# A change to a kernel

A Trainium2 kernel in Tile. Each change is traced through the code before it is run; then its result is given, and at the end why.

## The inputs

From the reference program:

~~~python
D_MODEL = 1024
BATCH = 1
SEQ = 512
DEPTH = 1
CHUNK = 64
RMS_EPS = 1e-6
N_BRANCHES = 3
GLA_HEADS = 4
GLA_DK = 128
GLA_DV = 128
GLA_GATE_RANK = 16
GLA_GATE_NORM = 16.0
GLA_KEY_W = GLA_HEADS * GLA_DK
GLA_VAL_W = GLA_HEADS * GLA_DV
ATT_HEADS = 8
ATT_HD = 64
ATT_W = ATT_HEADS * ATT_HD
ATT_LEFT_CHUNKS = 8
REL_MAX = 256
REL_SIZE = REL_MAX + CHUNK
GDN_HEADS = 4
GDN_DK = 128
GDN_DV = 128
GDN_KEY_W = GDN_HEADS * GDN_DK
GDN_VAL_W = GDN_HEADS * GDN_DV
GDN_CONV_CH = 2 * GDN_KEY_W + GDN_VAL_W
CONV_W = 4
FFN_HIDDEN = -(-(8 * D_MODEL) // (3 * 256)) * 256
IN_WIDTHS = (GLA_KEY_W, GLA_KEY_W, GLA_VAL_W, GLA_VAL_W, GLA_GATE_RANK,
             ATT_W, ATT_W, ATT_W,
             GDN_KEY_W, GDN_KEY_W, GDN_VAL_W, GDN_VAL_W, GDN_HEADS, GDN_HEADS,
             N_BRANCHES * D_MODEL)
IN_W = sum(IN_WIDTHS)
kernel_name = 'hybrid_gla_chunkattn_gdn_block'
F32 = jnp.float32
_first_inputs = setup_inputs
_narrow_inputs = setup_inputs
~~~

The reference program's inputs, by name, type and shape:

~~~text
x: float32 [1, 512, 1024]
mix_norm_g: float32 [1, 1024]
w_in: float32 [1, 1024, 8728]
gla_w_gate_up: float32 [1, 16, 512]
gla_b_gate: float32 [1, 512]
gla_norm_g: float32 [1, 128]
att_rel_bias: float32 [1, 8, 320]
gdn_conv_w: float32 [1, 4, 1536]
gdn_a_log: float32 [1, 4]
gdn_dt_bias: float32 [1, 4]
gdn_norm_g: float32 [1, 128]
w_branch_gla: float32 [1, 512, 1024]
w_branch_att: float32 [1, 512, 1024]
w_branch_gdn: float32 [1, 512, 1024]
w_out: float32 [1, 1024, 1024]
ffn_norm_g: float32 [1, 1024]
w_ffn_in: float32 [1, 1024, 5632]
w_ffn_out: float32 [1, 2816, 1024]
final_norm_g: float32 [1024]
~~~

## The kernel

This version passes the check below. Parts that the changes do not touch are left out, as marked.

~~~python
from contextlib import ExitStack
import numpy as np
import concourse.bass as bass
from concourse import mybir
F32 = mybir.dt.float32
F32R = mybir.dt.float32r
U32 = mybir.dt.uint32
AF = mybir.ActivationFunctionType
ALU = mybir.AluOpType
AX = mybir.AxisListType
PSUM = bass.MemoryType.PSUM
DRAM = bass.MemoryType.DRAM
P = 128
S = 512
D = 1024
KT = D // P
NT = S // P
H = 4
AH = 8
FH = 2816
FT = FH // P
EPS = 1e-6
NEG = -1e30
NU, ND, NTMP = 25, 16, 6
HP = 10000
LNEXP = "natural_log_exp_and_others"
C_BG, C_GLAG, C_GDNG, C_CONV, C_SGN, C_DT, C_AL, NPAR = 0, 4, 5, 6, 54, 55, 56, 57
def trunk(ctx, tc, a, out, dbg=None):
    nc = tc.nc
    dbg = dbg or {}
    def tap(name, ap):
        if name in dbg:
            nc.sync.dma_start(dbg[name], ap)
    cp = ctx.enter_context(tc.tile_pool(name="cp", bufs=1))
    wp = ctx.enter_context(tc.tile_pool(name="wp", bufs=3))
    up = ctx.enter_context(tc.tile_pool(name="up", bufs=NU))
    dp = ctx.enter_context(tc.tile_pool(name="dp", bufs=ND))
    tp = ctx.enter_context(tc.tile_pool(name="tp", bufs=NTMP))
    op = ctx.enter_context(tc.tile_pool(name="op", bufs=4))
    xp_ = ctx.enter_context(tc.tile_pool(name="xp", bufs=2))
    hp = ctx.enter_context(tc.tile_pool(name="hp", bufs=4))
    st = ctx.enter_context(tc.tile_pool(name="st", bufs=1))
    pb = ctx.enter_context(tc.tile_pool(name="pb", bufs=3, space=PSUM))
    pq = ctx.enter_context(tc.tile_pool(name="pq", bufs=5, space=PSUM))
    dr = ctx.enter_context(tc.tile_pool(name="dr", bufs=1, space=DRAM))
    cnt = [0]
    def nm(s):
        cnt[0] += 1
        return f"{s}_{cnt[0]}"
    def U(s, dt=F32):
        return up.tile([P, 512], dt, tag="u", name=nm(s))
    def DT(s, dt=F32):
        return dp.tile([P, 512], dt, tag="d", name=nm(s))
    def TT(s, dt=F32):
        return tp.tile([P, 512], dt, tag="t", name=nm(s))
    def XT_(s, tag, dt=F32):
        return xp_.tile([P, 512], dt, tag=tag, name=nm(s))
    def BIG(s):
        return pb.tile([P, 512], F32, tag="pb", name=nm(s))
    def SM(s):
        return pq.tile([P, 512], F32, tag="pq", name=nm(s))
    def h4(t):
        return t.rearrange("p (h n) -> p h n", n=128)
    V, A, G, T = nc.vector, nc.scalar, nc.gpsimd, nc.tensor
    def neg_abs(o, x):
        V.scalar_tensor_tensor(o, x, -1.0, x, op0=ALU.mult, op1=ALU.min)
    cst = cp.tile([P, 8 * P], F32, name="cst")
    nc.sync.dma_start(cst[:, 0:P], a["cst"][:, 0:P])
    ident = cst[:, 0:P]
    par = cp.tile([P, NPAR], F32, name="par")
    eps = cp.tile([P, 1], F32, name="eps")
    G.memset(eps, EPS)
    one = cp.tile([P, 1], F32, name="one")
    G.memset(one, 1.0)
    def bc_row(i):
        t = wp.tile([P, D], F32, tag="w", name=nm("gb"))
        src = a["gn"]
        nc.sync.dma_start(t, bass.AP(tensor=src.tensor, offset=src.offset + i * D, ap=[[0, P], [1, D]]))
        return t
    def load_w(src, n=1024):
        with tc.high_priority(offset=HP):
            raw = wp.tile([P, n], F32, tag="w", name=nm("w"))
            dst = raw if len(src.shape) == 2 else raw.rearrange("p (k c) -> p k c", c=src.shape[2])
            nc.sync.dma_start(dst, src)
            hi = wp.tile([P, n], F32R, tag="wh", name=nm("wh"), bufs=3)
            A.copy(hi, raw)
            lo = wp.tile([P, n], F32R, tag="wl", name=nm("wl"), bufs=3)
            V.tensor_tensor(lo, raw, hi.bitcast(F32), op=ALU.subtract)
        return hi, lo
    def mm3(ps, lh, ll, rh, rl, first, last):
        T.matmul(ps, lh, rh, start=first, stop=False)
        T.matmul(ps, lh, rl, start=False, stop=False)
        T.matmul(ps, ll, rh, start=False, stop=last)
    def preload(after):
        with tc.high_priority():
            p = A.preload_act_table_set(LNEXP)
        if after is not None:
            tc.add_manual_dep(p.ins, after.ins.name,
                              mybir.DependencyInfo(mybir.DependencyClass.NoSync, mybir.DependencyReason.DATA),
                              reason="act tables")
    def rsqrt(y, v):
        n = y.shape[1:]
        t = st.tile([P, 16], F32, tag="nw", name=nm("nw"), bufs=4)
        t = t[:, 0:int(np.prod(n))]
        if len(n) == 2:
            t = t.rearrange("p (a b) -> p a b", b=n[1])
        A.activation(t, v, AF.Ln)
        A.activation(y, t, AF.Exp, scale=-0.5)
        V.tensor_tensor(t, y, y, op=ALU.mult)
        V.tensor_tensor(t, t, v, op=ALU.mult)
        V.tensor_scalar(t, t, -0.5, 1.5, op0=ALU.mult, op1=ALU.add)
        V.tensor_tensor(y, y, t, op=ALU.mult)
    def rms_factor(xs):
        ss = st.tile([P, 2], F32, tag="ss", name=nm("ss"), bufs=4)
        for n in range(2):
            sq = TT("sq")
            A.activation(sq, xs[n], AF.Square, accum_out=ss[:, n:n + 1])
        V.tensor_tensor(ss[:, 0:1], ss[:, 0:1], ss[:, 1:2], op=ALU.add)
        V.tensor_scalar(ss[:, 0:1], ss[:, 0:1], 1.0 / D, EPS, op0=ALU.mult, op1=ALU.add)
        rsqrt(ss[:, 1:2], ss[:, 0:1])
        return ss[:, 1:2]
    def norm_T(xs, t, gb, hhi, hlo):
        rs = rms_factor(xs)
        for n in range(2):
            xn = TT("xn")
            V.scalar_tensor_tensor(xn, xs[n], rs, gb[:, 512 * n:512 * n + 512], op0=ALU.mult, op1=ALU.mult)
            ps = SM("nT")
            for k in range(4):
                T.transpose(ps[:, k * P:(k + 1) * P], xn[:, k * P:(k + 1) * P], ident)
            ph = h4(ps)
            A.copy(hhi[n][:, :, t * P:(t + 1) * P], ph)
            V.tensor_tensor(hlo[n][:, :, t * P:(t + 1) * P], ph,
                            hhi[n][:, :, t * P:(t + 1) * P].bitcast(F32), op=ALU.subtract)
    class HT:
        def __init__(self, s):
            self.h = [hp.tile([P, 4, S], F32R, tag="hT", name=nm(s + "h")) for _ in range(2)]
            self.l = [hp.tile([P, 4, S], F32R, tag="hT", name=nm(s + "l")) for _ in range(2)]
        def hi(self, k, sl=slice(None)):
            return self.h[k // 4][:, k % 4, sl]
        def lo(self, k, sl=slice(None)):
            return self.l[k // 4][:, k % 4, sl]
    preload(None)
    hT = HT("hT")
    xts = []
    for t in range(NT):
        xt = wp.tile([P, D], F32, tag="w", name=nm("x"))
# ... lines 147 to 151 left out
    smask = cp.tile([P, S], F32, name="smask")
    G.memset(smask, 1.0)
    G.memset(smask.rearrange("p (c n) -> p c n", n=P)[:, :, 0:1], 0.0)
    def pcol(i, sl=slice(None)):
        return par[sl, i:i + 1]
    def cs(c):
        return slice(c * P, (c + 1) * P)
    def bcn(t):
        return t.unsqueeze(2).to_broadcast([P, 4, P])
    def proj_T(src):
        wh, wl = load_w(src)
        ps = BIG("pj")
        for k in range(KT):
            mm3(ps, wh[:, cs(k)], wl[:, cs(k)], hT.hi(k), hT.lo(k), k == 0, k == KT - 1)
        return ps
    def proj_nat(i):
        outs = [U("val") for _ in range(NT)]
        for nh in range(2):
            w = [load_w(a["wv"][i, nh, kh]) for kh in range(2)]
            for tt in range(2):
                ps = BIG("pv")
                for t2 in range(2):
                    t = 2 * tt + t2
                    reg = ps[:, 256 * t2:256 * t2 + 256]
                    for k in range(KT):
                        wh, wl = w[k // 4]
                        r = slice((k % 4) * 256, (k % 4) * 256 + 256)
                        mm3(reg, hT.hi(k, cs(t)), hT.lo(k, cs(t)), wh[:, r], wl[:, r], k == 0, k == KT - 1)
                for t2 in range(2):
                    A.copy(outs[2 * tt + t2][:, 256 * nh:256 * nh + 256], ps[:, 256 * t2:256 * t2 + 256])
        return outs
    def gate_proj(base, s):
        r = []
        for i in range(2):
            z = op.tile([P, 2, S], F32, tag="o", name=nm(s))
            for h in range(2):
                ps = proj_T(a["wb"][base + 2 * i + h])
                A.copy(z[:, h, :], ps)
            preload(A.activation(z, z, AF.Silu))
            r += [z[:, 0, :], z[:, 1, :]]
        return r
    GQ, GK, GV, GZ, LR, LK, LQ, AQ, AK, MG = 0, 4, 8, 12, 16, 20, 24, 28, 32, 36
    gq, gk, gv = [], [], []
    for base, dst, cc in ((GK, gk, 4), (GV, gv, 8), (GQ, gq, 0)):
        for h in range(H):
            ps = proj_T(a["wb"][base + h])
# ... lines 198 to 212 left out
    lrs = U("lrs", F32R)[0:112]
# ... lines 214 to 216 left out
    negA = st.tile([8, 1], F32, name="negA")
# ... lines 218 to 222 left out
    V.tensor_scalar(ly, psl[R8], pcol(C_SGN, R8), pcol(C_DT, R8), op0=ALU.mult, op1=ALU.add)
    neg_abs(la, ly)
    A.activation(la, la, AF.Exp)
    A.activation(la, la, AF.Ln, bias=one[R8])
    V.scalar_tensor_tensor(la, ly, 0.0, la, op0=ALU.max, op1=ALU.add)
    V.tensor_scalar(la, la, negA, None, op0=ALU.mult)
    V.tensor_tensor_scan(gc, smask[R8], la, 0.0, op0=ALU.mult, op1=ALU.add)
# ... lines 230 to 241 left out
    def nat(s):
        return st.tile([P, H, NT], F32, name=s)
# ... lines 244 to 248 left out
    k2, q2, rs, bs, bb, nco, qe = nat("k2"), nat("q2"), nat("rs"), nat("bs"), nat("bb"), nat("nco"), nat("qe")
    def sumsq(ps, dst):
        sq = TT("sq")
        A.activation(sq, ps, AF.Square)
        V.tensor_reduce(dst, h4(sq), axis=AX.X, op=ALU.add)
    Ad = dr.tile([H, NT, P, P], F32, name="Ad")
    Td = dr.tile([2, H, NT, P, P], F32, name="Td")
    zero = TT("zero")
    G.memset(zero, 0.0)
    for i in range(2):
        for h in range(H):
            nc.gpsimd.dma_start(Td[i, h].rearrange("c i j -> i c j"), h4(zero))
    Ah, ATh = [], []
    for h in range(H):
        ps = SM("rb")
        T.matmul(ps, sel[:, h, :], gcs, start=True, stop=True)
        E = DT("E")
        V.tensor_tensor(h4(E), h4(ps), bcn(gcn[:, h, :]), op=ALU.subtract)
        V.tensor_copy(gl[:, h, :], h4(ps)[:, :, P - 1])
        eg = TT("eg")
        A.activation(eg, ps, AF.Exp)
        neg_abs(E, E)
        A.activation(E, E, AF.Exp)
        V.tensor_tensor(dj[:, h, :], gl[:, h, :], gcn[:, h, :], op=ALU.subtract)
        A.activation(dj[:, h, :], dj[:, h, :], AF.Exp)
        A.activation(egl[:, h, :], gl[:, h, :], AF.Exp)
        pk = SM("kT")
        for c in range(NT):
            T.transpose(pk[:, cs(c)], gk[h][:, cs(c)], ident)
        sumsq(pk, k2[:, h, :])
        ps = SM("qT")
        for c in range(NT):
            T.transpose(ps[:, cs(c)], gq[h][:, cs(c)], ident)
        sumsq(ps, q2[:, h, :])
        V.tensor_scalar(qe[:, h, :], q2[:, h, :], EPS, 128.0 * EPS, op0=ALU.add, op1=ALU.mult)
        V.tensor_scalar(k2[:, h, :], k2[:, h, :], EPS, None, op0=ALU.add)
        rsqrt(rs[:, h, :], k2[:, h, :])
# ... lines 286 to 288 left out
        Es = TT("Es")
        G.affine_select(h4(Es), h4(E), pattern=[[0, NT], [-1, P]], compare_op=ALU.is_gt, fill=0.0,
                        base=0, channel_multiplier=1)
        G.tensor_tensor(h4(Es), h4(Es), bcn(bb[:, h, :]), op=ALU.mult)
        G.affine_select(h4(E), h4(E), pattern=[[0, NT], [1, P]], compare_op=ALU.is_ge, fill=0.0,
                        base=0, channel_multiplier=-1)
        ps = SM("kk")
        for c in range(NT):
            T.matmul(ps[:, cs(c)], gk[h][:, cs(c)], gk[h][:, cs(c)], start=True, stop=True)
        am = DT("A")
        V.tensor_tensor(am, ps, Es, op=ALU.mult)
        nc.gpsimd.dma_start(Ad[h].rearrange("c i j -> i c j"), h4(am))
        Ah.append(am)
        ps = SM("qk")
        for c in range(NT):
            T.matmul(ps[:, cs(c)], gk[h][:, cs(c)], gq[h][:, cs(c)], start=True, stop=True)
        V.tensor_tensor(E, ps, E, op=ALU.mult)
        ATh.append(E)
        V.tensor_tensor(gq[h], gq[h], eg, op=ALU.mult)
        pv = SM("vT")
        for c in range(NT):
            T.transpose(pv[:, cs(c)], gv[h][:, cs(c)], ident)
        V.tensor_tensor(h4(gv[h]), h4(pv), bcn(bs[:, h, :]), op=ALU.mult)
    BK = wp.tile([P, D], F32, tag="w", name="BK").rearrange("p (i j) -> p i j", j=32)
    X = DT("X").rearrange("p (i j) -> p i j", j=16)
    TMP = TT("TMP")
    def dblk(t, b):
        r = t[:, :, 32 * b:32 * b + 32, 32 * b:32 * b + 32]
        return r.rearrange("h c i j -> (h c) i j")
    for b in range(4):
        for u in range(2):
            nc.gpsimd.dma_start(BK[64 * u + 16 * b:64 * u + 16 * b + 16], dblk(Ad, b))
    G.memset(X, 0.0)
    Xf = X.rearrange("p i j -> p (i j)")
    G.memset(Xf[0:64, 0:512:33], 1.0)
    G.memset(Xf[64:128, 16:512:33], 1.0)
    for j in range(31):
        n, w = 31 - j, j // 2 + 1
        tm = TMP[:, 0:n * w].rearrange("p (i j) -> p i j", j=w)
        V.tensor_tensor(tm, BK[:, j + 1:, j:j + 1].to_broadcast([P, n, w]),
                        X[:, j:j + 1, 0:w].to_broadcast([P, n, w]), op=ALU.mult)
        V.tensor_tensor(X[:, j + 1:, 0:w], X[:, j + 1:, 0:w], tm, op=ALU.subtract)
    XF = BK[0:64]
    V.tensor_copy(XF[:, :, 0:32:2], X[0:64])
    V.tensor_copy(XF[:, :, 1:32:2], X[64:128])
    XT = wp.tile([P, D], F32, tag="w", name="XT")[0:64].rearrange("p (i j) -> p i j", j=32)
    V.tensor_copy(XT.rearrange("p j i -> p i j"), XF)
    for b in range(4):
        nc.gpsimd.dma_start(dblk(Td[0], b), XF[16 * b:16 * b + 16])
        nc.gpsimd.dma_start(dblk(Td[1], b), XT[16 * b:16 * b + 16])
    Uh = []
    for h in range(H):
        Tt, Ut = DT("T"), DT("U")
        nc.gpsimd.dma_start(h4(Tt), Td[0, h].rearrange("c i j -> i c j"))
        nc.gpsimd.dma_start(h4(Ut), Td[1, h].rearrange("c i j -> i c j"))
        a4, t4, u4 = h4(Ah[h]), h4(Tt), h4(Ut)
        w1 = SM("w1")
        w1s = TT("w1s")
        for o in (0, 64):
            lo_, hi_ = slice(o, o + 32), slice(o + 32, o + 64)
            for c in range(NT):
                T.matmul(w1[lo_, 32 * c:32 * c + 32], a4[hi_, c, lo_], u4[hi_, c, hi_], start=True, stop=True,
                         tile_position=(o + 32, o))
            A.copy(w1s[lo_, 0:128], w1[lo_, 0:128])
        y1 = SM("y1")
        for o in (0, 64):
# ... lines 355 to 364 left out
        L, R = slice(0, 64), slice(64, 128)
# ... lines 366 to 369 left out
        w2s = TT("w2s")
        A.copy(w2s[L, 0:256], w2[L, 0:256])
        y2 = SM("y2")
        for c in range(NT):
# ... lines 374 to 376 left out
        Uh.append(Ut)
    zg = gate_proj(GZ, "zg")
    def head_out(ps, epsc, gcol, gate, mk):
        ss = st.tile([P, NT], F32, tag="hss", name=nm("hss"), bufs=4)
        f = st.tile([P, NT], F32, tag="hsf", name=nm("hsf"), bufs=4)
        sumsq(ps, ss)
        if epsc is None:
            V.tensor_scalar(ss, ss, 1.0 / 128, 128.0 * EPS, op0=ALU.mult, op1=ALU.add)
        else:
            V.scalar_tensor_tensor(ss, ss, 1.0 / 128, epsc, op0=ALU.mult, op1=ALU.add)
        rsqrt(f, ss)
        on = TT("on")
        V.tensor_tensor(h4(on), h4(ps), bcn(f), op=ALU.mult)
        pt = SM("oT")
        for c in range(NT):
            T.transpose(pt[:, cs(c)], on[:, cs(c)], ident)
        og = TT("og")
        V.scalar_tensor_tensor(og, pt, pcol(gcol), gate, op0=ALU.mult, op1=ALU.mult)
        oh, ol = mk("oh", F32R), mk("ol", F32R)
        A.copy(oh, og)
        V.tensor_tensor(ol, og, oh.bitcast(F32), op=ALU.subtract)
        return oh, ol
    def S1(s):
        return st.tile([P, P], F32, tag="S1", name=nm(s), bufs=8)
    o_gdn = []
    for h in range(H):
        vb = gv[h]
        pk = SM("kT")
# ... lines 405 to 409 left out
        for c in range(NT):
# ... lines 411 to 415 left out
            pn = SM("vn")
            T.matmul(pn[:, 0:P], Uh[h][:, cs(c)], vb[:, cs(c)], start=True, stop=True)
            A.copy(vb[:, cs(c)], pn[:, 0:P])
            if c < NT - 1:
                pu = SM("S")
                T.matmul(pu[:, 0:P], kn[:, cs(c)], vb[:, cs(c)], start=True, stop=True)
                Sn = S1("S")
# ... lines 423 to 427 left out
        po = SM("o")
# ... lines 429 to 432 left out
        o_gdn.append(head_out(po, qe[:, h, :], C_GDNG, zg[h], DT))
    tap("ogdn", o_gdn[0][0].bitcast(F32))
    tap("ogdnl", o_gdn[0][1].bitcast(F32))
    aq, ak = [], []
    for base, dst in ((AK, ak), (AQ, aq)):
        for i in range(4):
            ps = proj_T(a["wb"][base + i])
            o = U("aqk")
            A.copy(o, ps)
            dst.append(o)
    av = proj_nat(1)
    o_att = []
    for pr_ in range(4):
        te = []
        for hh in range(2):
# ... lines 448 to 451 left out
        oh, ol = U("oh", F32R), U("ol", F32R)
        for qb in range(NT):
            nk = P * (qb + 1)
            PT = []
            for hh in range(2):
# ... lines 457 to 459 left out
                L = TT("L")
                V.scalar_tensor_tensor(L[:, 0:nk], ps[:, 0:nk], 0.125, te[hh][:, 512 - nk:512],
                                       op0=ALU.mult, op1=ALU.add)
                mx = st.tile([P, 2], F32, tag="mx", name=nm("mx"), bufs=8)
# ... lines 464 to 467 left out
                pt = SM("pT")
                for kt in range(qb + 1):
                    T.transpose(pt[:, cs(kt)], L[:, cs(kt)], ident)
# ... lines 471 to 481 left out
        o_att.append((oh, ol))
    tap("oatt", o_att[0][0].bitcast(F32))
    tap("oattl", o_att[0][1].bitcast(F32))
    wgr = XT_("wgr", "toe")[0:112]
    nc.sync.dma_start(wgr, a["wgu"])
    wgh = U("wgh", F32R)[0:112]
    A.copy(wgh, wgr)
    V.tensor_tensor(wgh[96:112], wgr[96:112], wgh[96:112].bitcast(F32), op=ALU.subtract)
    lg, lk, lq = [], [], []
    for h in range(H):
        ps = SM("zg")
        T.matmul(ps, wgh[:, cs(h)], lrs, start=True, stop=True)
        e, m = TT("e"), U("g")
        V.tensor_scalar(e, ps, pcol(C_BG + h), None, op0=ALU.add)
        V.tensor_scalar(m, ps, pcol(C_BG + h), 0.0, op0=ALU.add, op1=ALU.min)
        neg_abs(e, e)
        A.activation(e, e, AF.Exp)
        A.activation(e, e, AF.Ln, bias=one)
        G.tensor_tensor(m, m, e, op=ALU.subtract)
        V.tensor_tensor_scan(m, smask, m, 0.0, op0=ALU.mult, op1=ALU.add)
        lg.append(m)
    lv = proj_nat(0)
    for h in range(H):
        for base, dst in ((LK, lk), (LQ, lq)):
            ps = proj_T(a["wb"][base + h])
            o = U("lqk")
            A.copy(o, ps)
            dst.append(o)
    rg = gate_proj(LR, "rg")
    I16 = 1.0 / 16.0
    o_gla = []
    for h in range(H):
        sc = XT_("sc", "sc")
        ps = SM("dg")
        for c in range(NT):
            T.matmul(ps[:, cs(c)], lk[h][:, cs(c)], lq[h][:, cs(c)], start=True, stop=True)
        V.tensor_tensor(h4(sc), h4(ps), ident.unsqueeze(1).to_broadcast([P, NT, P]), op=ALU.mult)
        for li in range(7):
# ... lines 520 to 522 left out
            def lvl(t):
                return t.rearrange("p (n s b) -> p n s b", s=2, b=b)
# ... lines 525 to 531 left out
            mask = cst[:, (1 + li) * P:(2 + li) * P].bitcast(U32).unsqueeze(1).to_broadcast([P, NT, P])
# ... lines 533 to 536 left out
        gvw = h4(lg[h])
        e = TT("eq")
        A.activation(e, lg[h], AF.Exp, scale=I16)
        x = TT("ek")
        G.tensor_tensor(h4(x), gvw[:, :, P - 1:P].to_broadcast([P, NT, P]), gvw, op=ALU.subtract)
        A.activation(x, x, AF.Exp, scale=I16)
        eg = st.tile([P, NT], F32, name=nm("legl"))
        V.tensor_copy(eg, h4(e)[:, :, P - 1])
        V.tensor_tensor(lq[h], lq[h], e, op=ALU.mult)
        V.tensor_tensor(lk[h], lk[h], x, op=ALU.mult)
        pk = SM("kT")
        for c in range(NT - 1):
            T.transpose(pk[:, cs(c)], lk[h][:, cs(c)], ident)
        kt = TT("lkn")
        A.copy(kt[:, 0:3 * P], pk[:, 0:3 * P])
        Sp = []
        for c in range(NT - 1):
            pu = SM("S")
            T.matmul(pu[:, 0:P], kt[:, cs(c)], lv[c][:, cs(h)], start=True, stop=True)
            Sn = S1("S")
# ... lines 557 to 561 left out
        po = SM("o")
# ... lines 563 to 566 left out
        o_gla.append(head_out(po, None, C_GLAG, rg[h], U))
    tap("ogla", o_gla[0][0].bitcast(F32))
    tap("oglal", o_gla[0][1].bitcast(F32))
    y = [None] * KT
    branches = [o_gdn, o_att, o_gla]
    def merge_gate(b, mb):
        z = op.tile([P, 2, S], F32, tag="o", name=nm("gate"))
        for i in range(2):
            ps = proj_T(a["wb"][MG + 8 * b + 2 * mb + i])
            A.copy(z[:, i, :], ps)
        preload(A.activation(z, z, AF.Sigmoid))
        return z
    def merge_branch(b, mb, z):
        w = load_w(a["wbr"][b, mb])
        for i in range(2):
            m = 2 * mb + i
            pr = BIG("br")
            for k in range(4):
                r = slice(i * 512 + k * P, i * 512 + (k + 1) * P)
                oh, ol = branches[b][k]
                mm3(pr, w[0][:, r], w[1][:, r], oh, ol, k == 0, k == 3)
            if b == 0:
                y[m] = DT("y")
                V.tensor_tensor(y[m], pr, z[:, i, :], op=ALU.mult)
            else:
                t = TT("yt")
                V.tensor_tensor(t, pr, z[:, i, :], op=ALU.mult)
                G.tensor_tensor(y[m], y[m], t, op=ALU.add)
    todo = [(b, mb) for b in range(3) for mb in range(4)]
    z = merge_gate(*todo[0])
    for i, (b, mb) in enumerate(todo):
        zn = merge_gate(*todo[i + 1]) if i + 1 < len(todo) else None
        merge_branch(b, mb, z)
        z = zn
    tap("y0", y[0])
    yh, yl = [], []
# ... lines 603 to 605 left out
        V.tensor_tensor(j, y[m], i.bitcast(F32), op=ALU.subtract)
        yh.append(i)
        yl.append(j)
    po = {}
# ... lines 610 to 612 left out
    KB = 6
    w = {}
    def out_mm(k, t, n):
        r = slice(512 * n, 512 * n + 512)
        mm3(po[t, n], yh[k][:, cs(t)], yl[k][:, cs(t)], w[k][0][:, r], w[k][1][:, r], k == 0, k == KT - 1)
# ... lines 618 to 626 left out
    for t in range(NT):
# ... lines 628 to 630 left out
        xt = [U("x2") for _ in range(2)]
        for n in range(2):
            r = slice(512 * n, 512 * n + 512)
            nc.sync.dma_start(xt[n], a["x"][cs(t), r])
            V.tensor_tensor(xt[n], po[t, n], xt[n], op=ALU.add)
# ... lines 636 to 641 left out
    def ffn_out(k, t, n, ps):
        if (k // 2, n) not in fw:
            src = a["wfo"][2 * (k // 2):2 * (k // 2) + 2, :, 512 * n:512 * n + 512].rearrange("k p c -> p k c")
            fw[k // 2, n] = load_w(src)
        wh, wl = fw[k // 2, n]
        hh, hl = hid[k]
        r = slice(512 * (k % 2), 512 * (k % 2) + 512)
        mm3(ps, hh[:, cs(t)], hl[:, cs(t)], wh[:, r], wl[:, r], k == 0, k == FT - 1)
    for m in range(FT):
# ... lines 651 to 659 left out
        V.tensor_tensor(s, s, pr[1], op=ALU.mult)
        if m < 4:
            ho = op.tile([P, 2, S], F32R, tag="o", name=nm("ho"))
# ... lines 663 to 670 left out
        V.tensor_tensor(hl, s, hh.bitcast(F32), op=ALU.subtract)
# ... lines 672 to 679 left out
        V.tensor_tensor(x2[t][0], acc[t], x2[t][0], op=ALU.add)
    acc = [(BIG if t < 3 else SM)("acc2") for t in range(NT)]
    KF = 18
# ... lines 683 to 688 left out
        V.tensor_tensor(x2[t][1], acc[t], x2[t][1], op=ALU.add)
# ... lines 690 to 701 left out
    (lq, lk, lv, lr, llr, aq, ak, av, gq, gk, gv, gz, ga, gbb, mg, _) = off
    def grp(c0, n):
        b = w[:, c0:c0 + n * P].reshape(KT, P, n, P)
        return b.transpose(2, 1, 0, 3).reshape(n, P, KT * P)
    r["wb"] = np.concatenate([grp(c, 4) for c in (gq, gk, gv, gz, lr, lk, lq, aq, ak)] + [grp(mg, 24)])
    def vgrp(c0):
        b = w[:, c0:c0 + 512].reshape(2, 4, P, 2, 256)
        return b.transpose(3, 0, 2, 1, 4).reshape(2, 2, P, 1024)
# ... lines 710 to 752 left out
def kernel(**inputs):
# ... lines 754 to 758 left out
    for name, v in pack(inputs).items():
        arrays[f"in_{name}"] = v
        args[name] = nc.dram_tensor(f"in_{name}", v.shape, mybir.dt.from_np(v.dtype), kind="ExternalInput").ap()
    out = nc.dram_tensor("out_0", (S, D), F32, kind="ExternalOutput").ap()
# ... lines 763 to 768 left out
~~~

## The check

Each version is built for the chip and then run in the instruction-level simulator with its race detector on. The run must end, and the outputs must be finite and agree with the reference within bounds. A version can fail by a data race, a semaphore race, a deadlock, NaN or inf, wrong values, a read of memory that it has not written, or a refusal by the build. The simulator fills memory that was never written with NaN and refuses most reads of bytes that still belong to an earlier tile. Tile gives a tile its slot at its first write; tiles of one tag take their slots in the order in which the code first writes them, while other ready work may be reordered; a deadlock over slots is found when the kernel is built.

## Change 1, to the kernel above

~~~diff
--- before.py
+++ after.py
@@ -21,7 +21,7 @@
 FT = FH // P
 EPS = 1e-6
 NEG = -1e30
-NU, ND, NTMP = 25, 16, 6
+NU, ND, NTMP = 29, 16, 6
 HP = 10000
 LNEXP = "natural_log_exp_and_others"
 C_BG, C_GLAG, C_GDNG, C_CONV, C_SGN, C_DT, C_AL, NPAR = 0, 4, 5, 6, 54, 55, 56, 57
@@ -82,9 +82,9 @@
             raw = wp.tile([P, n], F32, tag="w", name=nm("w"))
             dst = raw if len(src.shape) == 2 else raw.rearrange("p (k c) -> p k c", c=src.shape[2])
             nc.sync.dma_start(dst, src)
-            hi = wp.tile([P, n], F32R, tag="wh", name=nm("wh"), bufs=3)
+            hi = wp.tile([P, n], F32R, tag="wh", name=nm("wh"), bufs=2)
             A.copy(hi, raw)
-            lo = wp.tile([P, n], F32R, tag="wl", name=nm("wl"), bufs=3)
+            lo = wp.tile([P, n], F32R, tag="wl", name=nm("wl"), bufs=2)
             V.tensor_tensor(lo, raw, hi.bitcast(F32), op=ALU.subtract)
         return hi, lo
     def mm3(ps, lh, ll, rh, rl, first, last):
@@ -177,6 +177,7 @@
                         wh, wl = w[k // 4]
                         r = slice((k % 4) * 256, (k % 4) * 256 + 256)
                         mm3(reg, hT.hi(k, cs(t)), hT.lo(k, cs(t)), wh[:, r], wl[:, r], k == 0, k == KT - 1)
+                adv(GRP)
                 for t2 in range(2):
                     A.copy(outs[2 * tt + t2][:, 256 * nh:256 * nh + 256], ps[:, 256 * t2:256 * t2 + 256])
         return outs
@@ -187,10 +188,44 @@
             for h in range(2):
                 ps = proj_T(a["wb"][base + 2 * i + h])
                 A.copy(z[:, h, :], ps)
+                adv(GRP)
             preload(A.activation(z, z, AF.Silu))
             r += [z[:, 0, :], z[:, 1, :]]
         return r
     GQ, GK, GV, GZ, LR, LK, LQ, AQ, AK, MG = 0, 4, 8, 12, 16, 20, 24, 28, 32, 36
+    now = [0.0]
+    chains = []
+    def spawn(gen):
+        chains.append([now[0], gen])
+        return gen
+    def step(c):
+        try:
+            lat, pe = next(c[1])
+            c[0] += lat
+            now[0] += pe
+        except StopIteration:
+            chains.remove(c)
+    def adv(us):
+        now[0] += us
+        while True:
+            due = [c for c in chains if c[0] <= now[0]]
+            if not due:
+                return
+            step(min(due, key=lambda c: c[0]))
+    def drain(gen):
+        while any(c[1] is gen for c in chains):
+            c = min(chains, key=lambda c: c[0])
+            now[0] = max(now[0], c[0])
+            step(c)
+    def turns(gens):
+        gens = list(gens)
+        while gens:
+            for g in list(gens):
+                try:
+                    lat, pe = next(g)
+                    yield lat / len(gens), pe
+                except StopIteration:
+                    gens.remove(g)
     gq, gk, gv = [], [], []
     for base, dst, cc in ((GK, gk, 4), (GV, gv, 8), (GQ, gq, 0)):
         for h in range(H):
@@ -251,6 +286,33 @@
         sq = TT("sq")
         A.activation(sq, ps, AF.Square)
         V.tensor_reduce(dst, h4(sq), axis=AX.X, op=ALU.add)
+    def head_out(ps, epsc, gcol, gate, mk, dst, h):
+        ss = st.tile([P, NT], F32, tag="hss", name=nm("hss"), bufs=4)
+        f = st.tile([P, NT], F32, tag="hsf", name=nm("hsf"), bufs=4)
+        sumsq(ps, ss)
+        if epsc is None:
+            V.tensor_scalar(ss, ss, 1.0 / 128, 128.0 * EPS, op0=ALU.mult, op1=ALU.add)
+        else:
+            V.scalar_tensor_tensor(ss, ss, 1.0 / 128, epsc, op0=ALU.mult, op1=ALU.add)
+        rsqrt(f, ss)
+        yield 3.0, 0
+        on = TT("on")
+        V.tensor_tensor(h4(on), h4(ps), bcn(f), op=ALU.mult)
+        pt = SM("oT")
+        for c in range(NT):
+            T.transpose(pt[:, cs(c)], on[:, cs(c)], ident)
+        yield 1.2, 0.5
+        og = TT("og")
+        V.scalar_tensor_tensor(og, pt, pcol(gcol), gate, op0=ALU.mult, op1=ALU.mult)
+        oh, ol = mk("oh", F32R), mk("ol", F32R)
+        A.copy(oh, og)
+        V.tensor_tensor(ol, og, oh.bitcast(F32), op=ALU.subtract)
+        dst[h] = (oh, ol)
+        yield 1.5, 0
+    def S1(s):
+        return st.tile([P, P], F32, tag="S1", name=nm(s), bufs=8)
+    def S1(s):
+        return st.tile([P, P], F32, tag="S1", name=nm(s), bufs=8)
     Ad = dr.tile([H, NT, P, P], F32, name="Ad")
     Td = dr.tile([2, H, NT, P, P], F32, name="Td")
     zero = TT("zero")
@@ -258,8 +320,11 @@
     for i in range(2):
         for h in range(H):
             nc.gpsimd.dma_start(Td[i, h].rearrange("c i j -> i c j"), h4(zero))
-    Ah, ATh = [], []
-    for h in range(H):
+    Ah, ATh, Uh, zg, o_gdn = [None] * H, [None] * H, [None] * H, [], [None] * H
+    def dblk(t, b):
+        r = t[:, :, 32 * b:32 * b + 32, 32 * b:32 * b + 32]
+        return r.rearrange("h c i j -> (h c) i j")
+    def gdn_pre(h):
         ps = SM("rb")
         T.matmul(ps, sel[:, h, :], gcs, start=True, stop=True)
         E = DT("E")
@@ -267,80 +332,88 @@
         V.tensor_copy(gl[:, h, :], h4(ps)[:, :, P - 1])
         eg = TT("eg")
         A.activation(eg, ps, AF.Exp)
+        yield 1.2, 0.2
+        pk = SM("kT")
+        for c in range(NT):
+            T.transpose(pk[:, cs(c)], gk[h][:, cs(c)], ident)
+        sumsq(pk, k2[:, h, :])
         neg_abs(E, E)
         A.activation(E, E, AF.Exp)
+        yield 1.5, 0.5
+        pq2 = SM("qT")
+        for c in range(NT):
+            T.transpose(pq2[:, cs(c)], gq[h][:, cs(c)], ident)
+        sumsq(pq2, q2[:, h, :])
         V.tensor_tensor(dj[:, h, :], gl[:, h, :], gcn[:, h, :], op=ALU.subtract)
         A.activation(dj[:, h, :], dj[:, h, :], AF.Exp)
         A.activation(egl[:, h, :], gl[:, h, :], AF.Exp)
-        pk = SM("kT")
-        for c in range(NT):
-            T.transpose(pk[:, cs(c)], gk[h][:, cs(c)], ident)
-        sumsq(pk, k2[:, h, :])
-        ps = SM("qT")
-        for c in range(NT):
-            T.transpose(ps[:, cs(c)], gq[h][:, cs(c)], ident)
-        sumsq(ps, q2[:, h, :])
+        yield 1.5, 0.5
         V.tensor_scalar(qe[:, h, :], q2[:, h, :], EPS, 128.0 * EPS, op0=ALU.add, op1=ALU.mult)
         V.tensor_scalar(k2[:, h, :], k2[:, h, :], EPS, None, op0=ALU.add)
         rsqrt(rs[:, h, :], k2[:, h, :])
         V.tensor_tensor(bs[:, h, :], rs[:, h, :], beta[:, h, :], op=ALU.mult)
         V.tensor_tensor(bb[:, h, :], bs[:, h, :], rs[:, h, :], op=ALU.mult)
         V.scalar_tensor_tensor(nco[:, h, :], bb[:, h, :], -1.0, egc[:, h, :], op0=ALU.mult, op1=ALU.mult)
+        yield 2.0, 0
         Es = TT("Es")
         G.affine_select(h4(Es), h4(E), pattern=[[0, NT], [-1, P]], compare_op=ALU.is_gt, fill=0.0,
                         base=0, channel_multiplier=1)
         G.tensor_tensor(h4(Es), h4(Es), bcn(bb[:, h, :]), op=ALU.mult)
         G.affine_select(h4(E), h4(E), pattern=[[0, NT], [1, P]], compare_op=ALU.is_ge, fill=0.0,
                         base=0, channel_multiplier=-1)
-        ps = SM("kk")
-        for c in range(NT):
-            T.matmul(ps[:, cs(c)], gk[h][:, cs(c)], gk[h][:, cs(c)], start=True, stop=True)
+        pkk = SM("kk")
+        for c in range(NT):
+            T.matmul(pkk[:, cs(c)], gk[h][:, cs(c)], gk[h][:, cs(c)], start=True, stop=True)
         am = DT("A")
-        V.tensor_tensor(am, ps, Es, op=ALU.mult)
+        V.tensor_tensor(am, pkk, Es, op=ALU.mult)
         nc.gpsimd.dma_start(Ad[h].rearrange("c i j -> i c j"), h4(am))
-        Ah.append(am)
-        ps = SM("qk")
-        for c in range(NT):
-            T.matmul(ps[:, cs(c)], gk[h][:, cs(c)], gq[h][:, cs(c)], start=True, stop=True)
-        V.tensor_tensor(E, ps, E, op=ALU.mult)
-        ATh.append(E)
+        Ah[h] = am
+        yield 2.0, 0.9
+        pqk = SM("qk")
+        for c in range(NT):
+            T.matmul(pqk[:, cs(c)], gk[h][:, cs(c)], gq[h][:, cs(c)], start=True, stop=True)
+        V.tensor_tensor(E, pqk, E, op=ALU.mult)
+        ATh[h] = E
         V.tensor_tensor(gq[h], gq[h], eg, op=ALU.mult)
+        yield 1.5, 0.9
         pv = SM("vT")
         for c in range(NT):
             T.transpose(pv[:, cs(c)], gv[h][:, cs(c)], ident)
         V.tensor_tensor(h4(gv[h]), h4(pv), bcn(bs[:, h, :]), op=ALU.mult)
-    BK = wp.tile([P, D], F32, tag="w", name="BK").rearrange("p (i j) -> p i j", j=32)
-    X = DT("X").rearrange("p (i j) -> p i j", j=16)
-    TMP = TT("TMP")
-    def dblk(t, b):
-        r = t[:, :, 32 * b:32 * b + 32, 32 * b:32 * b + 32]
-        return r.rearrange("h c i j -> (h c) i j")
-    for b in range(4):
-        for u in range(2):
-            nc.gpsimd.dma_start(BK[64 * u + 16 * b:64 * u + 16 * b + 16], dblk(Ad, b))
-    G.memset(X, 0.0)
-    Xf = X.rearrange("p i j -> p (i j)")
-    G.memset(Xf[0:64, 0:512:33], 1.0)
-    G.memset(Xf[64:128, 16:512:33], 1.0)
-    for j in range(31):
-        n, w = 31 - j, j // 2 + 1
-        tm = TMP[:, 0:n * w].rearrange("p (i j) -> p i j", j=w)
-        V.tensor_tensor(tm, BK[:, j + 1:, j:j + 1].to_broadcast([P, n, w]),
-                        X[:, j:j + 1, 0:w].to_broadcast([P, n, w]), op=ALU.mult)
-        V.tensor_tensor(X[:, j + 1:, 0:w], X[:, j + 1:, 0:w], tm, op=ALU.subtract)
-    XF = BK[0:64]
-    V.tensor_copy(XF[:, :, 0:32:2], X[0:64])
-    V.tensor_copy(XF[:, :, 1:32:2], X[64:128])
-    XT = wp.tile([P, D], F32, tag="w", name="XT")[0:64].rearrange("p (i j) -> p i j", j=32)
-    V.tensor_copy(XT.rearrange("p j i -> p i j"), XF)
-    for b in range(4):
-        nc.gpsimd.dma_start(dblk(Td[0], b), XF[16 * b:16 * b + 16])
-        nc.gpsimd.dma_start(dblk(Td[1], b), XT[16 * b:16 * b + 16])
-    Uh = []
-    for h in range(H):
+        yield 1.0, 0.5
+    def gdn_inv():
+        BK = wp.tile([P, D], F32, tag="w", name="BK").rearrange("p (i j) -> p i j", j=32)
+        X = DT("X").rearrange("p (i j) -> p i j", j=16)
+        TMP = TT("TMP")
+        for b in range(4):
+            for u in range(2):
+                nc.gpsimd.dma_start(BK[64 * u + 16 * b:64 * u + 16 * b + 16], dblk(Ad, b))
+        G.memset(X, 0.0)
+        Xf = X.rearrange("p i j -> p (i j)")
+        G.memset(Xf[0:64, 0:512:33], 1.0)
+        G.memset(Xf[64:128, 16:512:33], 1.0)
+        yield 14.0, 0
+        for j in range(31):
+            n, w = 31 - j, j // 2 + 1
+            tm = TMP[:, 0:n * w].rearrange("p (i j) -> p i j", j=w)
+            V.tensor_tensor(tm, BK[:, j + 1:, j:j + 1].to_broadcast([P, n, w]),
+                            X[:, j:j + 1, 0:w].to_broadcast([P, n, w]), op=ALU.mult)
+            V.tensor_tensor(X[:, j + 1:, 0:w], X[:, j + 1:, 0:w], tm, op=ALU.subtract)
+            yield 0.5, 0
+        XF = BK[0:64]
+        V.tensor_copy(XF[:, :, 0:32:2], X[0:64])
+        V.tensor_copy(XF[:, :, 1:32:2], X[64:128])
+        XT = wp.tile([P, D], F32, tag="w", name="XT")[0:64].rearrange("p (i j) -> p i j", j=32)
+        V.tensor_copy(XT.rearrange("p j i -> p i j"), XF)
+        for b in range(4):
+            nc.gpsimd.dma_start(dblk(Td[0], b), XF[16 * b:16 * b + 16])
+            nc.gpsimd.dma_start(dblk(Td[1], b), XT[16 * b:16 * b + 16])
+        yield 12.0, 0
+    def gdn_lvl(h):
         Tt, Ut = DT("T"), DT("U")
         nc.gpsimd.dma_start(h4(Tt), Td[0, h].rearrange("c i j -> i c j"))
         nc.gpsimd.dma_start(h4(Ut), Td[1, h].rearrange("c i j -> i c j"))
+        yield 4.0, 0
         a4, t4, u4 = h4(Ah[h]), h4(Tt), h4(Ut)
         w1 = SM("w1")
         w1s = TT("w1s")
@@ -350,6 +423,7 @@
                 T.matmul(w1[lo_, 32 * c:32 * c + 32], a4[hi_, c, lo_], u4[hi_, c, hi_], start=True, stop=True,
                          tile_position=(o + 32, o))
             A.copy(w1s[lo_, 0:128], w1[lo_, 0:128])
+        yield 1.5, 0.5
         y1 = SM("y1")
         for o in (0, 64):
             lo_, hi_ = slice(o, o + 32), slice(o + 32, o + 64)
@@ -362,6 +436,7 @@
                             op0=ALU.mult)
             V.tensor_scalar(t4[hi_, :, lo_], y1[hi_, 0:128].rearrange("p (h n) -> p h n", n=32), -1.0, None,
                             op0=ALU.mult)
+        yield 2.0, 0.8
         L, R = slice(0, 64), slice(64, 128)
         w2 = SM("w2")
         for c in range(NT):
@@ -369,37 +444,15 @@
                      tile_position=(64, 0))
         w2s = TT("w2s")
         A.copy(w2s[L, 0:256], w2[L, 0:256])
+        yield 1.5, 0.5
         y2 = SM("y2")
         for c in range(NT):
             T.matmul(y2[L, 64 * c:64 * c + 64], t4[L, c, L], w2s[L, 64 * c:64 * c + 64], start=True, stop=True,
                      tile_position=(0, 0))
         V.tensor_scalar(u4[L, :, R], y2[L, 0:256].rearrange("p (h n) -> p h n", n=64), -1.0, None, op0=ALU.mult)
-        Uh.append(Ut)
-    zg = gate_proj(GZ, "zg")
-    def head_out(ps, epsc, gcol, gate, mk):
-        ss = st.tile([P, NT], F32, tag="hss", name=nm("hss"), bufs=4)
-        f = st.tile([P, NT], F32, tag="hsf", name=nm("hsf"), bufs=4)
-        sumsq(ps, ss)
-        if epsc is None:
-            V.tensor_scalar(ss, ss, 1.0 / 128, 128.0 * EPS, op0=ALU.mult, op1=ALU.add)
-        else:
-            V.scalar_tensor_tensor(ss, ss, 1.0 / 128, epsc, op0=ALU.mult, op1=ALU.add)
-        rsqrt(f, ss)
-        on = TT("on")
-        V.tensor_tensor(h4(on), h4(ps), bcn(f), op=ALU.mult)
-        pt = SM("oT")
-        for c in range(NT):
-            T.transpose(pt[:, cs(c)], on[:, cs(c)], ident)
-        og = TT("og")
-        V.scalar_tensor_tensor(og, pt, pcol(gcol), gate, op0=ALU.mult, op1=ALU.mult)
-        oh, ol = mk("oh", F32R), mk("ol", F32R)
-        A.copy(oh, og)
-        V.tensor_tensor(ol, og, oh.bitcast(F32), op=ALU.subtract)
-        return oh, ol
-    def S1(s):
-        return st.tile([P, P], F32, tag="S1", name=nm(s), bufs=8)
-    o_gdn = []
-    for h in range(H):
+        Uh[h] = Ut
+        yield 1.5, 0.5
+    def gdn_rec(h):
         vb = gv[h]
         pk = SM("kT")
         for c in range(NT - 1):
@@ -413,9 +466,11 @@
                 T.matmul(pp[:, 0:P], gk[h][:, cs(c)], Sp[-1], start=True, stop=True)
                 V.scalar_tensor_tensor(vb[:, cs(c)], pp[:, 0:P], nco[:, h, c:c + 1], vb[:, cs(c)],
                                        op0=ALU.mult, op1=ALU.add)
+                yield 1.0, 0.2
             pn = SM("vn")
             T.matmul(pn[:, 0:P], Uh[h][:, cs(c)], vb[:, cs(c)], start=True, stop=True)
             A.copy(vb[:, cs(c)], pn[:, 0:P])
+            yield 1.0, 0.2
             if c < NT - 1:
                 pu = SM("S")
                 T.matmul(pu[:, 0:P], kn[:, cs(c)], vb[:, cs(c)], start=True, stop=True)
@@ -425,24 +480,21 @@
                 else:
                     V.scalar_tensor_tensor(Sn, Sp[-1], egl[:, h, c:c + 1], pu[:, 0:P], op0=ALU.mult, op1=ALU.add)
                 Sp.append(Sn)
+                yield 1.0, 0.2
         po = SM("o")
         for c in range(NT):
             if c > 0:
                 T.matmul(po[:, cs(c)], gq[h][:, cs(c)], Sp[c - 1], start=True, stop=False)
             T.matmul(po[:, cs(c)], ATh[h][:, cs(c)], vb[:, cs(c)], start=c == 0, stop=True)
-        o_gdn.append(head_out(po, qe[:, h, :], C_GDNG, zg[h], DT))
-    tap("ogdn", o_gdn[0][0].bitcast(F32))
-    tap("ogdnl", o_gdn[0][1].bitcast(F32))
-    aq, ak = [], []
-    for base, dst in ((AK, ak), (AQ, aq)):
-        for i in range(4):
-            ps = proj_T(a["wb"][base + i])
-            o = U("aqk")
-            A.copy(o, ps)
-            dst.append(o)
-    av = proj_nat(1)
-    o_att = []
-    for pr_ in range(4):
+        yield 1.0, 1.5
+        yield from head_out(po, qe[:, h, :], C_GDNG, zg[h], DT, o_gdn, h)
+    def gdn_chain():
+        yield from turns([gdn_pre(h) for h in range(H)])
+        yield from gdn_inv()
+        yield from turns([gdn_lvl(h) for h in range(H)])
+        yield from turns([gdn_rec(h) for h in range(H)])
+    aq, ak, av, o_att = [], [], [], [None] * 4
+    def att_pair(pr_):
         te = []
         for hh in range(2):
             t = XT_("toe", "toe")
@@ -452,7 +504,7 @@
         oh, ol = U("oh", F32R), U("ol", F32R)
         for qb in range(NT):
             nk = P * (qb + 1)
-            PT = []
+            Ls, PT = [], []
             for hh in range(2):
                 rows = slice(64 * hh, 64 * hh + 64)
                 ps = SM("sc")
@@ -465,9 +517,12 @@
                 A.activation(L[:, 0:nk], L[:, 0:nk], AF.Exp, bias=mx[:, 0:1], accum_out=mx[:, 1:2])
                 V.reciprocal(mx[:, 1:2], mx[:, 1:2])
                 V.tensor_scalar(L[:, 0:nk], L[:, 0:nk], mx[:, 1:2], None, op0=ALU.mult)
+                Ls.append(L)
+                yield 0.5 + 0.4 * (qb + 1), 0.22 * (qb + 1)
+            for hh in range(2):
                 pt = SM("pT")
                 for kt in range(qb + 1):
-                    T.transpose(pt[:, cs(kt)], L[:, cs(kt)], ident)
+                    T.transpose(pt[:, cs(kt)], Ls[hh][:, cs(kt)], ident)
                 p_ = XT_("PT", "pt")
                 A.copy(p_[:, 0:nk], pt[:, 0:nk])
                 PT.append(p_)
@@ -479,38 +534,34 @@
                              start=kt == 0, stop=kt == qb, tile_position=(0, 64 * hh))
             A.copy(oh[:, cs(qb)], po[:, 0:P])
             V.tensor_tensor(ol[:, cs(qb)], po[:, 0:P], oh[:, cs(qb)].bitcast(F32), op=ALU.subtract)
-        o_att.append((oh, ol))
-    tap("oatt", o_att[0][0].bitcast(F32))
-    tap("oattl", o_att[0][1].bitcast(F32))
-    wgr = XT_("wgr", "toe")[0:112]
-    nc.sync.dma_start(wgr, a["wgu"])
-    wgh = U("wgh", F32R)[0:112]
-    A.copy(wgh, wgr)
-    V.tensor_tensor(wgh[96:112], wgr[96:112], wgh[96:112].bitcast(F32), op=ALU.subtract)
-    lg, lk, lq = [], [], []
-    for h in range(H):
-        ps = SM("zg")
-        T.matmul(ps, wgh[:, cs(h)], lrs, start=True, stop=True)
-        e, m = TT("e"), U("g")
-        V.tensor_scalar(e, ps, pcol(C_BG + h), None, op0=ALU.add)
-        V.tensor_scalar(m, ps, pcol(C_BG + h), 0.0, op0=ALU.add, op1=ALU.min)
-        neg_abs(e, e)
-        A.activation(e, e, AF.Exp)
-        A.activation(e, e, AF.Ln, bias=one)
-        G.tensor_tensor(m, m, e, op=ALU.subtract)
-        V.tensor_tensor_scan(m, smask, m, 0.0, op0=ALU.mult, op1=ALU.add)
-        lg.append(m)
-    lv = proj_nat(0)
-    for h in range(H):
-        for base, dst in ((LK, lk), (LQ, lq)):
-            ps = proj_T(a["wb"][base + h])
-            o = U("lqk")
-            A.copy(o, ps)
-            dst.append(o)
-    rg = gate_proj(LR, "rg")
+            yield 0.5, 0.5 * (qb + 1)
+        o_att[pr_] = (oh, ol)
+    def att_chain():
+        for p_ in range(4):
+            yield from att_pair(p_)
+    lg, lk, lq, lv, rg, o_gla = [], [], [], [], [], [None] * H
     I16 = 1.0 / 16.0
-    o_gla = []
-    for h in range(H):
+    def gla_decay():
+        wgr = XT_("wgr", "toe")[0:112]
+        nc.sync.dma_start(wgr, a["wgu"])
+        wgh = U("wgh", F32R)[0:112]
+        A.copy(wgh, wgr)
+        V.tensor_tensor(wgh[96:112], wgr[96:112], wgh[96:112].bitcast(F32), op=ALU.subtract)
+        for h in range(H):
+            m = U("g")
+            ps = SM("zg")
+            T.matmul(ps, wgh[:, cs(h)], lrs, start=True, stop=True)
+            e = TT("e")
+            V.tensor_scalar(e, ps, pcol(C_BG + h), None, op0=ALU.add)
+            V.tensor_scalar(m, ps, pcol(C_BG + h), 0.0, op0=ALU.add, op1=ALU.min)
+            neg_abs(e, e)
+            A.activation(e, e, AF.Exp)
+            A.activation(e, e, AF.Ln, bias=one)
+            G.tensor_tensor(m, m, e, op=ALU.subtract)
+            V.tensor_tensor_scan(m, smask, m, 0.0, op0=ALU.mult, op1=ALU.add)
+            lg.append(m)
+            yield 4.0, 0.2
+    def gla_head(h):
         sc = XT_("sc", "sc")
         ps = SM("dg")
         for c in range(NT):
@@ -529,11 +580,13 @@
             A.activation(x, x, AF.Exp, scale=I16)
             V.tensor_tensor(xv[:, :, 0, :], xv[:, :, 0, :], kv[:, :, 0, :], op=ALU.mult)
             V.tensor_tensor(xv[:, :, 1, :], xv[:, :, 1, :], qv[:, :, 1, :], op=ALU.mult)
+            yield 1.0, 0
             mask = cst[:, (1 + li) * P:(2 + li) * P].bitcast(U32).unsqueeze(1).to_broadcast([P, NT, P])
             ps = SM("lv")
             for c in range(NT):
                 T.matmul(ps[:, cs(c)], x[:, cs(c)], x[:, cs(c)], start=True, stop=True)
             V.copy_predicated(h4(sc), mask, h4(ps))
+            yield 1.0, 0.9
         gvw = h4(lg[h])
         e = TT("eq")
         A.activation(e, lg[h], AF.Exp, scale=I16)
@@ -544,11 +597,13 @@
         V.tensor_copy(eg, h4(e)[:, :, P - 1])
         V.tensor_tensor(lq[h], lq[h], e, op=ALU.mult)
         V.tensor_tensor(lk[h], lk[h], x, op=ALU.mult)
+        yield 2.0, 0
         pk = SM("kT")
         for c in range(NT - 1):
             T.transpose(pk[:, cs(c)], lk[h][:, cs(c)], ident)
         kt = TT("lkn")
         A.copy(kt[:, 0:3 * P], pk[:, 0:3 * P])
+        yield 1.0, 0.4
         Sp = []
         for c in range(NT - 1):
             pu = SM("S")
@@ -559,14 +614,42 @@
             else:
                 V.scalar_tensor_tensor(Sn, Sp[-1], eg[:, c:c + 1], pu[:, 0:P], op0=ALU.mult, op1=ALU.add)
             Sp.append(Sn)
+        yield 1.5, 0.7
         po = SM("o")
         for c in range(NT):
             if c > 0:
                 T.matmul(po[:, cs(c)], lq[h][:, cs(c)], Sp[c - 1], start=True, stop=False)
             T.matmul(po[:, cs(c)], sc[:, cs(c)], lv[c][:, cs(h)], start=c == 0, stop=True)
-        o_gla.append(head_out(po, None, C_GLAG, rg[h], U))
-    tap("ogla", o_gla[0][0].bitcast(F32))
-    tap("oglal", o_gla[0][1].bitcast(F32))
+        yield 1.0, 1.5
+        yield from head_out(po, None, C_GLAG, rg[h], U, o_gla, h)
+    def gla_chain():
+        yield from turns([gla_head(0), gla_head(1)])
+        yield from turns([gla_head(2), gla_head(3)])
+    GRP = 5.2
+    cg = spawn(gdn_chain())
+    zg += gate_proj(GZ, "zg")
+    for base, dst in ((AK, ak), (AQ, aq)):
+        for i in range(4):
+            ps = proj_T(a["wb"][base + i])
+            o = U("aqk")
+            A.copy(o, ps)
+            dst.append(o)
+            adv(GRP)
+    av += proj_nat(1)
+    cd = spawn(gla_decay())
+    drain(cg)
+    ca = spawn(att_chain())
+    lv += proj_nat(0)
+    drain(cd)
+    for h in range(H):
+        for base, dst in ((LK, lk), (LQ, lq)):
+            ps = proj_T(a["wb"][base + h])
+            o = U("lqk")
+            A.copy(o, ps)
+            dst.append(o)
+            adv(GRP)
+    rg += gate_proj(LR, "rg")
+    cl = spawn(gla_chain())
     y = [None] * KT
     branches = [o_gdn, o_att, o_gla]
     def merge_gate(b, mb):
@@ -574,6 +657,7 @@
         for i in range(2):
             ps = proj_T(a["wb"][MG + 8 * b + 2 * mb + i])
             A.copy(z[:, i, :], ps)
+            adv(GRP)
         preload(A.activation(z, z, AF.Sigmoid))
         return z
     def merge_branch(b, mb, z):
@@ -592,13 +676,19 @@
                 t = TT("yt")
                 V.tensor_tensor(t, pr, z[:, i, :], op=ALU.mult)
                 G.tensor_tensor(y[m], y[m], t, op=ALU.add)
+            adv(GRP / 2)
     todo = [(b, mb) for b in range(3) for mb in range(4)]
+    ends = [cg, ca, cl]
     z = merge_gate(*todo[0])
     for i, (b, mb) in enumerate(todo):
         zn = merge_gate(*todo[i + 1]) if i + 1 < len(todo) else None
+        drain(ends[b])
         merge_branch(b, mb, z)
         z = zn
     tap("y0", y[0])
+    for n_, o_ in (("ogdn", o_gdn), ("oatt", o_att), ("ogla", o_gla)):
+        tap(n_, o_[0][0].bitcast(F32))
+        tap(n_ + "l", o_[0][1].bitcast(F32))
     yh, yl = [], []
     for m in range(KT):
         i, j = U("yh", F32R), U("yl", F32R)
@@ -631,8 +721,9 @@
         xt = [U("x2") for _ in range(2)]
         for n in range(2):
             r = slice(512 * n, 512 * n + 512)
-            nc.sync.dma_start(xt[n], a["x"][cs(t), r])
-            V.tensor_tensor(xt[n], po[t, n], xt[n], op=ALU.add)
+            xr = XT_("xr", "toe")
+            nc.sync.dma_start(xr, a["x"][cs(t), r])
+            V.tensor_tensor(xt[n], po[t, n], xr, op=ALU.add)
         x2.append(xt)
         norm_T(xt, t, gb, h2.h, h2.l)
     tap("x2", x2[0][0])
~~~

### Trace

1. The hunks in order.
 - `NU` goes 25 to 29 (tag "u"). `load_w` cuts "wh" and "wl" from 3 buffers to 2.
 - `proj_nat`, `gate_proj`, `merge_gate` and `merge_branch` call `adv`. New helpers are `spawn`, `step`, `adv`, `drain` and `turns`.
 - `head_out` moves up, becomes a generator and writes `dst[h]`. `S1` is defined twice, both with tag "S1", `bufs=8`, pool `st`.
 - The GDN loops become `gdn_pre`, `gdn_inv`, `gdn_lvl` and `gdn_rec`. Heads run four abreast through `turns` and use tags "d", "t", "pq", "w" and "S1".
 - Attention becomes `att_pair`, with `Ls` holding two "t" tiles. The decay becomes `gla_decay`; GLA becomes `gla_head`, two abreast.
 - A driver spawns and drains the chains. The taps move. The residual load goes through `xr`, tag "toe".

2. Space. Four more "u" tiles are 4 × 2 KiB = +8 KiB per partition. One "wh" and one "wl" less, at 4 KiB each, are −8 KiB. `xr` joins an existing tag of the same size. The net change is zero.

3. "wh"/"wl" at 2. `proj_nat` holds `w = [load_w(...) for kh in range(2)]`, two of each, and its `adv` runs only chain code. No chain body (`gdn_*`, `att_pair`, `gla_*`) calls `load_w`, so no third tile is asked for while both are held. The output projection and the FFN keep weights in `w` and `fw`; their load order is partly left out, and nothing is concluded there.

4. Names and generator mechanics. `GRP` is read in `proj_nat` and `gate_proj` but set before their first calls. `zg[h]` is read in `gdn_rec`, while `zg +=` lands only after `gate_proj` returns. Can the chain get there early? Four `adv(5.2)` give 20.8, and `gdn_pre` adds at most 4 × 3.5 = 14 of PE time, so `now` is about 35. The chain needs about 10.7 + 14 + 15.5 + 12 = 52 before `gdn_lvl` even starts. So `zg` is full in time. `av` is filled before `ca` is spawned, and `lv` and `rg` before `cl`. No chain calls `adv`, so no generator is re-entered.

5. Tag "u", 29 slots. The lines making `gq`, `gk` and `gv` are left out; taking 12 tiles there, plus `lrs` 1, `aqk` 8 and `val` 4, gives 25. `gla_decay` adds `wgh` 1 and three `g` tiles: 29. The fourth `m` is first written after the matmul that reads `wgh` and `lrs` for the last time, so two slots can come back. The count fits, barely.

6. Tag "d", 16 slots. Four `E` and four `A` are 8, and `X` makes 9. `X` ends with the copies to `XF`, before the `Td` loads. Then four `T` and four `U` give 16. In `gdn_rec`, `A` and `T` are gone: 4 `E` + 4 `U` + 8 `oh`/`ol` = 16. Fits.

7. Tag "t", 6 slots. `gdn_pre` keeps `eg` from its first step to the "qk" step, four heads, and `sq` or `Es` comes and goes inside a step: 5. Any "t" use in the left-out lines of `gdn_rec` (`kn` is made there) is not counted.

8. Tag "pq", 5 slots. In `gdn_rec` only `po` outlives a yield, and then `pt` replaces it: `on` reads `po` before `pt` is written. Four heads hold four, and the decay's `zg` tile lives inside one step. The maximum is 5.

9. Tag "S1", 8 slots, with four heads interleaved. The lines in `gdn_rec` are `Sn = S1("S")`, under `if c < NT - 1:`, and `Sp.append(Sn)`. That is three tiles per head (c = 0, 1, 2). The reads that end them are `T.matmul(po[:, cs(c)], gq[h][:, cs(c)], Sp[c - 1], start=True, stop=False)` for c = 1, 2, 3. They stand after the whole c loop, so a head keeps all three tiles until its `po`. The old code ran one head at a time, so 3 were live, perhaps more with overlap, within 8.

10. Order under `turns([gdn_rec(h) for h in range(H)])`: each round takes one step from heads 0, 1, 2 and 3.
 - c = 0: the "vn" round, then the "S" round. Four S1 tiles written, 4 slots used.
 - c = 1: "pp", "vn" and "S" rounds. Four more, 8 slots used.
 - c = 2: the "pp" and "vn" rounds read `Sp[-1]`, which are the c = 1 tiles. The "S" round then asks for a ninth tile for head 0, while `Sp[0]` and `Sp[1]` of all four heads still await `po`.
 All 12 are needed before any `po`.

11. Can another order free a slot? Head 0's `Sp[0]` is released by its `po` matmul at c = 1. `po = SM("o")` is a "pq" tile, and tiles of one tag are first written in code order. Ahead of it stands head 0's c = 3 `pp`, whose first write is `T.matmul(pp[:, 0:P], gk[h][:, cs(c)], Sp[-1], start=True, stop=True)`, with `Sp[-1]` the c = 2 tile. That tile is the ninth S1, which has no slot. So the ninth S1 waits on `po`, `po` on `pp` at c = 3, and `pp` on the ninth S1. The cycle holds for any reordering of ready work. The TensorE page also states that matmuls start and complete in program order, which leaves no path round it on the PE queue.

12. Could the second `def S1` change the count? Both carry `bufs=8`, and the second only rebinds the name. `cd` and `ca` take no S1 tile, and GLA is spawned only after `drain(cg)`, so no other user matters. GLA itself takes two heads × 3 = 6, which fits.

13. Remaining places.
 - "o", 4 slots: `zg` 2 are gone before `rg` 2, and `z` and `zn` make 4.
 - `att_pair`: `Ls` holds 2 "t" tiles. "pt" has two slots for two `PT` tiles.
 - `xr` is written by its DMA before `V.tensor_tensor` reads it, an SBUF operand beside one PSUM operand, which is legal.
 - DRAM: `BK` reads `Ad` only after all four `gdn_pre` have been issued, and Tile tracks those accesses.

14. Weighing. Most counts were sized to the limit for four-abreast heads ("d" 16, "u" 29, "pq" 5), but "S1" stayed at 8 against 12 live tiles. That cycle does not depend on timing and appears when slots are assigned, before any value is computed. The expected failure is a slot deadlock found when the kernel is built.

Verdict before the run: it deadlocks (chance of passing: 4 in 100).

### Result

The version deadlocked.

~~~text
DeadlockException: Deadlock detected!
Tile S_288_1745 (needed by I-1746, InstTensorScalarPtr from kernel.py::481) is waiting for a slot of tag 'S1' of pool 'st' (bufs=8); all of that tag's slots are held by S_256_1665, S_258_1669, S_260_1673, S_262_1677, S_272_1705, S_274_1709, S_276_1713, S_278_1717.
Tile toe_452_2571 (needed by I-2572, InstDMACopy from kernel.py::501) is waiting for a slot of tag 'toe' of pool 'xp' (bufs=2); all of that tag's slots are held by toe_394_2331, toe_395_2334.
Tile pv_576_3005 (needed by I-3006, InstMatmult from kernel.py::91) is waiting for a slot of tag 'pb' of pool 'pb' (bufs=3); all of that tag's slots are held by pv_388_2266, pv_446_2497, pv_524_2789.
Tile wh_605_3157 (needed by I-3158, InstTensorCopy from kernel.py::86) is waiting for a slot of tag 'wh' of pool 'wp' (bufs=2); all of that tag's slots are held by wh_519_2779, wh_522_2785.
Tile w_619_3254 (needed by I-3255, InstDMACopy from kernel.py::84) is waiting for a slot of tag 'w' of pool 'wp' (bufs=3); all of that tag's slots are held by w_604_3155, w_609_3188, w_614_3221.
If the tiles on a line above must be live at the same time, raise bufs= for their tag or give some of them another tag.
  line 854, in kernel: with _tile.TileContext(nc) as tc:
~~~

## Trying a fix

Steps 9 to 11 found it. `S_288_1745` is the ninth "S1" tile, head 0's c = 2 state; the eight holders run from `S_256_1665` to `S_278_1717`. Twelve states must have room. One "d" tile per head supplies it without growing SBUF, since `A` and `T` are finished by then.

~~~diff
--- before.py
+++ after.py
@@ -455,4 +455,5 @@
     def gdn_rec(h):
         vb = gv[h]
+        sb = DT("S")
         pk = SM("kT")
         for c in range(NT - 1):
@@ -475,5 +476,5 @@
                 pu = SM("S")
                 T.matmul(pu[:, 0:P], kn[:, cs(c)], vb[:, cs(c)], start=True, stop=True)
-                Sn = S1("S")
+                Sn = sb[:, cs(c)]
                 if c == 0:
                     V.tensor_copy(Sn, pu[:, 0:P])
~~~

The three states of a head become disjoint 128-column slices of one tile, so `gdn_rec` asks for no "S1". Tag "d" then holds 4 `E`, 4 `U` and 4 state tiles, 12 of 16. All four `po` steps precede the first `oh`, so the eight outputs find slots as `E`, `U` and the states end. GLA needs 6 of 8 "S1". SBUF does not grow. The remaining risk is another tag, "t" or "u", whose shortage this deadlock hid. Chance of passing: 83 in 100.

The patched version passed the check.

The run confirms that the states fit in tag "d" and that no hidden shortage of "t" or "u" shows in this check; the patched version was not run on a chip. The patch cures the fault for the check and keeps the four heads abreast. It gives up four of the "d" slots during `gdn_rec`, and ties a head's three states to one release. The second `def S1` is redundant and may go.

## Why change 1 failed

The rule that decides it is in the checker's statement: tiles of one tag are first written in code order. The `pp` of c = 3 and `po` share tag "pq", so `po` cannot go first and release a state. Before the change the heads ran one after another, three "S1" tiles each, with a head's `po` standing in code order before the next head's states.

On a chip. The build stops while the instructions are being ordered, so no program exists and nothing reaches a chip.

The trace in hindsight. The forecast was right, and steps 9 and 11 decided it. Step 10 has the right count, but is false in 'the "pp" and "vn" rounds read `Sp[-1]`': the `pn` matmul reads `Uh[h]` and `vb`; at c = 2 `pp` and the state update read `Sp[-1]`. Step 11's TensorE queue order does not decide a build-time cycle; the code order of "pq" does. Step 5 took 12 tiles from left-out lines and stops at the decay: it does not count the attention's `oh` and `ol`, `lv` or the `lqk` tiles, so its "fits" covers only that part. Step 7 left `kn` uncounted, and also `w1s` of `gdn_lvl`, which each of the four heads may hold across a yield. The patched version's pass shows that the limits of "u", "t" and "pq", as they stand after change 1, suffice in that check.

To carry over. When a loop over heads is turned into interleaved generators, multiply each tag's tiles that stay live to a late read by the number of heads in flight, and compare with `bufs`. Check as well whether that late read stands in code order behind the write that would be short of a slot.
